# A change to a kernel

A Trainium2 kernel in raw Bass. Each change is traced through the code before it is run; then its result is given, and at the end why.

## The inputs

From the reference program:

~~~python
D_MODEL = 1024
BATCH = 1
SEQ = 512
DEPTH = 2
MEM_LEN = 256
Q_BLOCK = 128
MAX_GROUPS = 8
N_BRANCHES = 4
BRANCH_WIDTH = 256
MLA_HEADS = 4
MLA_NOPE = 64
MLA_ROPE = 32
MLA_V = 64
MLA_Q_RANK = 384
MLA_KV_RANK = 256
ROPE_THETA = 10000.0
SB_HEADS = 4
SB_HEAD_DIM = 64
FOX_HEADS = 4
FOX_HEAD_DIM = 64
MEM_HEADS = 4
MEM_HEAD_DIM = 64
MERGE_RANK = 128
RMS_EPS = 1e-6
LN_EPS = 1e-5
DEEPNORM_ALPHA = (2 * DEPTH) ** 0.25
DEEPNORM_BETA = (8 * DEPTH) ** -0.25
IN_SPLITS = (
    MLA_Q_RANK,
    MLA_KV_RANK,
    MLA_ROPE,
    3 * SB_HEADS * SB_HEAD_DIM,
    3 * FOX_HEADS * FOX_HEAD_DIM,
    FOX_HEADS,
    MEM_HEADS * MEM_HEAD_DIM,
    N_BRANCHES * BRANCH_WIDTH,
    MERGE_RANK,
)
IN_WIDTH = sum(IN_SPLITS)
HEAD_DIM = 64
GRID_W = 64
NQ_A = 4
NKV_A = 2
NQ_B = 4
NKV_B = 2
NH_C = 4
NQ_D = 4
NKV_D = 2
DIFF_DIM = HEAD_DIM // 2
BRANCH_W = 4 * HEAD_DIM
D_MIX = 4 * BRANCH_W
WINDOW = 128
NA_KH = 8
NA_KW = 16
EPS = 1e-6
NEG_INF = -1e30
_drawn_inputs = setup_inputs
def setup_inputs(seed=0):
    out = dict(first_inputs(seed))
    for name, value in second_inputs(seed + 1).items():
        if name != "x":
            out[name + "_2"] = value
    return out
def setup_inputs(seed=0):
    import zlib
    import numpy as np
    out = dict(_drawn_inputs(seed))
    spreads = {}
    factors = {'mem': 5.462,
     'mla_q_norm': 8.0,
     'mla_w_qb': 4.766,
     'mla_kv_norm': 8.0,
     'mla_w_kvb': 3.329,
     'fox_forget_bias': 3.524,
     'w_mem_kv': 5.187,
     'norm_g_2': 4.154,
     'qn_a_2': 8.0,
     'kn_a_2': 8.0,
     'sink_b_2': 8.0,
     'rpb_c_2': 8.0,
     'lam_q2_2': 4.734,
     'lam_k2_2': 8.0,
     'subln_d_2': 8.0,
     'final_g_2': 2.779}
    for name, (base, spread) in spreads.items():
        noise = np.random.default_rng([zlib.crc32(name.encode()), seed]).standard_normal(out[name].shape)
        drawn = base * np.exp(spread * noise) if base else spread * noise
        out[name] = __import__('jax').numpy.asarray(drawn.astype(out[name].dtype))
    for name, factor in factors.items():
        out[name] = (out[name] * factor).astype(out[name].dtype)
    return out
~~~

## The kernel

This version passes the check below. Parts that the changes do not touch are left out, as marked.

~~~python
from contextlib import ExitStack
import numpy as np
import concourse.bass as bass
import concourse.mybir as mybir
F32 = mybir.dt.float32
F32R = mybir.dt.float32r
I32 = mybir.dt.int32
ALU = mybir.AluOpType
ACT = mybir.ActivationFunctionType
AXX = mybir.AxisListType.X
P = 128
S = 512
D = 1024
# ... lines 14 to 18 left out
CONST_COLS = {}
# ... lines 20 to 91 left out
        self.sem, self.n, self.todo, self.seen, self.serial = sem, 0, [], {}, False
    def wait(self, tokens):
        for t in tokens:
            if t is None:
                continue
            if isinstance(t, (list,)):
                self.wait(t)
                continue
            sem, value = t
            if self.seen.get(id(sem), 0) < value:
                self.seen[id(sem)] = value
                self.todo.append(("w", sem, value))
    def op(self, fn, *after, inc=True):
        self.wait(after)
        if self.serial and self.n:
            self.wait([(self.sem, self.n)])
        if inc:
            self.n += 1
        self.todo.append(("i", fn, self.sem if inc else None))
        return (self.sem, self.n) if inc else None
    def dma(self, out, in_, sem, *after, slow=False):
        self.wait(after)
        sem[1] += 16
        s = sem[0]
        self.todo.append(("i", lambda e: e.dma_start(out, in_, allow_slow_non_contiguous=slow).then_inc(s, 16), None))
        return (s, sem[1])
# ... lines 118 to 127 left out
        self.ap, self.free, self.busy = ap, [], False
# ... lines 129 to 131 left out
    def take(self):
        for _ in self.bufs:
            b = self.bufs[self.i % len(self.bufs)]
            self.i += 1
            if not b.busy:
                break
        assert not b.busy
        b.busy = True
        was, b.free = b.free, []
        return b, was
    @staticmethod
    def give(b, *tokens):
        b.busy = False
        b.free = list(tokens)
# ... lines 146 to 149 left out
def build(nc, ctx, a, out):
    def sb(name, shape, dt=F32):
        return ctx.enter_context(nc.sbuf_tensor(name, shape, dt))
    def semaphore(name):
        return ctx.enter_context(nc.semaphore(name))
    PE, DV, AC, PL, SP = (Queue(semaphore(f"s_{n}")) for n in ("pe", "dve", "act", "pool", "sp"))
    PL.serial = True
    nsem = [0]
    def dsem():
        nsem[0] += 1
        return [semaphore(f"d{nsem[0]}"), 0]
    cst = sb("cst", [P, CONSTS.shape[1]])
    xh, xl = sb("xh", [P, 8, S], F32R), sb("xl", [P, 8, S], F32R)
    yh, yl = sb("yh", [P, 8, S], F32R), sb("yl", [P, 8, S], F32R)
    wr = sb("wr", [P, 2, 2048])
    wh, wl = sb("wh", [P, 2, 2048], F32R), sb("wl", [P, 2, 2048], F32R)
    setA = sb("setA", [P, 5120])
    setB = sb("setB", [P, 4096])
# ... lines 168 to 170 left out
    tmpz, nwt = sb("tmpz", [P, S]), sb("nwt", [P, S])
    tbias = sb("tbias", [P, 2, 896])
    tabs = sb("tabs", [P, 2, S])
    par = sb("par", [P, 96])
    small = sb("small", [P, 24, 4])
    fwh, fwl = sb("fwh", [P, 8, 36], F32R), sb("fwl", [P, 8, 36], F32R)
    banks = [ctx.enter_context(nc.psum_tensor(f"pb{i}", [P, S], F32)) for i in range(8)]
    def C(name, p0=0, p1=P):
        lo, hi = CONST_COLS[name]
        return cst[p0:p1, lo:hi]
# ... lines 181 to 184 left out
    SC = Ring([b[:, :] for b in banks[2:5]])
    TR = Ring([b[:, :] for b in banks[5:7]])
    OB = Ring([b[:, :] for b in banks[7:8]])
    TM = Ring([tmp[:, i, :] for i in range(3)])
    TA = Ring([tmp[:, i, :] for i in range(3, 6)])
    ALL = Ring([])
    ALL.bufs = G.bufs + SC.bufs + TR.bufs + OB.bufs
    GR = [ALL]
# ... lines 193 to 195 left out
    U = Ring([u[:, 0, :, :], u[:, 1, :, :]])
# ... lines 197 to 199 left out
        return nc.dram_tensor(name, (S, D), F32, kind="Internal").ap().rearrange("(t p) c -> p t c", p=P)
    def act(out_, in_, f, *after, scale=1.0, bias=None, accum=None):
        b = C("zero", 0, in_.shape[0]) if bias is None else bias
        kw = {} if accum is None else {"accum_out": accum}
        return AC.op(lambda e: e.activation(out_, in_, f, bias=b, scale=scale, **kw), *after)
    def copy(E, out_, in_, *after):
        if E is AC:
            return AC.op(lambda e: e.copy(out_, in_), *after)
        return E.op(lambda e: e.tensor_copy(out_, in_), *after)
    def tt(E, out_, x, y, op, *after):
        return E.op(lambda e: e.tensor_tensor(out_, x, y, op), *after)
    def ts(E, out_, x, s1, s2, op0, op1, *after):
        if op1 is None:
            return E.op(lambda e: e.tensor_scalar(out_, x, s1, None, op0), *after)
        return E.op(lambda e: e.tensor_scalar(out_, x, s1, s2, op0, op1), *after)
    def stt(out_, x, s, y, op0, op1, *after):
        return DV.op(lambda e: e.scalar_tensor_tensor(out_, x, s, y, op0, op1), *after)
    def mm(out_, l, r, start, stop, *after, inc=None, skip=False):
        return PE.op(lambda e: e.matmul(out_, l, r, start=start, stop=stop, skip_group_check=skip), *after,
                     inc=stop if inc is None else inc)
    def trans(out_, in_, n, *after, inc=False):
        return PE.op(lambda e: e.transpose(out_, in_, C("ident", 0, n)), *after, inc=inc)
    d_c = dsem()
    n_head = CONST_COLS["ones"][0]
    t_cst = SP.dma(cst[:, 0:n_head], a["consts"][:, 0:n_head], d_c)
    for q in (PE, DV, AC, PL):
        q.wait([t_cst])
    d_par = dsem()
    with_col = {}
    ncol = [0]
    def param(name, n, src, p0=0, p1=P):
        if name not in with_col:
# ... lines 232 to 271 stand in the diff
        return z
    specs = []
    def wspec(name, kc, cols, pieces):
        specs.append((name, kc, cols, pieces))
    def rows(src):
        return src.rearrange("(k p) c -> p k c", p=P)
    def win(l, c0, c1, name):
        wspec(name, 8, c1 - c0, [((0, 8), (0, c1 - c0), rows(a["w_in"][l][:, c0:c1]))])
    def build_specs():
# ... lines 281 to 304 left out
        for l in range(2):
# ... lines 306 to 317 left out
            for m in range(5):
                c = slice(256 * m, 256 * m + 256) if m < 4 else slice(0, D)
                pieces = []
                for b in (range(3) if m < 4 else (3,)):
# ... lines 322 to 325 left out
                    else:
                        for s in range(2):
# ... lines 328 to 334 stand in the diff
    loaded, halved, used = {}, {}, {}
    def wload():
# ... lines 337 to 340 left out
        name, kc, cols, pieces = specs[j]
        v = wr[:, j % 2, 0:kc * cols].rearrange("p (k c) -> p k c", k=kc)
        for pc in pieces:
            (k0, k1), (c0, c1), src = pc[0:3]
            p0, p1 = pc[3] if len(pc) > 3 else (0, P)
            t = SP.dma(v[p0:p1, k0:k1, c0:c1], src, wsem[j % 2], *(halved[j - 2] if j >= 2 else []))
# ... lines 347 to 353 left out
        name, kc, cols, _ = specs[j]
# ... lines 355 to 358 left out
    def tick():
        if not parts_due:
            return
        j, c0, c1 = parts_due.pop(0)
        r, h_, l_ = (x[:, j % 2, c0:c1] for x in (wr, wh, wl))
        t1 = copy(AC, h_, r, loaded[j], *(used[j - 2] if j >= 2 else []))
        t2 = tt(PL if (c0 // 512) % 2 else DV, l_, r, h_.bitcast(F32), ALU.subtract, t1, loaded[j])
        halved[j] += [t1, t2]
        if not parts_due:
            wload()
    def wnext(name):
        i = st["i"]
        assert specs[i][0] == name, (specs[i][0], name)
        if i == 0:
            wsplit()
        while parts_due:
            tick()
        wsplit()
        st["i"] += 1
        _, kc, cols, _ = specs[i]
        n = kc * cols
        return (i, wh[:, i % 2, 0:n].rearrange("p (k c) -> p k c", k=kc),
                wl[:, i % 2, 0:n].rearrange("p (k c) -> p k c", k=kc), halved[i])
    def wdone(w, t):
        used[w[0]] = [t]
# ... lines 384 to 393 left out
    def drain(g):
        while True:
            try:
                next(g)
            except StopIteration as e:
                return e.value
    def gemm_fm(w, cols, act_h, act_l, ks, after, N=S):
        b, was = GR[0].take()
        M = cols.stop - cols.start
        _, h_, l_, tw = w
        pairs = [(h_[:, k, cols], l_[:, k, cols], act_h[:, k, 0:N], act_l[:, k, 0:N]) for k in ks]
        ps = b.ap[0:M, 0:N]
        t = yield from three(ps, pairs, was, tw, after)
        return b, ps, t
    def gemm_tok(w, tile, cols, act_h, act_l, ks, after, b=None, was=None, off=0):
        _, h_, l_, tw = w
        if b is None:
            b, was = GR[0].take()
        tl = slice(128 * tile, 128 * tile + 128)
        n = cols.stop - cols.start
        ps = b.ap[:, off:off + n]
        pairs = [(act_h[:, k, tl], act_l[:, k, tl], h_[:, k, cols], l_[:, k, cols]) for k in ks]
        t = yield from three(ps, pairs, was, tw, after)
        return b, ps, t
    def split(hout, lout, src, *after, el=None):
        t1 = copy(AC, hout, src, *after)
        t2 = tt(el or DV, lout, src, hout.bitcast(F32), ALU.subtract, t1, *after)
        return [t1, t2]
# ... lines 422 to 428 left out
        t2 = tt(DV, x, rs, rs, ALU.mult, *after)
# ... lines 430 to 432 left out
    def rsqrt_wide(out_, v, dim, after, was):
        t = rsqrt_from(out_, v, 1.0 / dim, "eps6", after, was)
        nb, nwas = TN.take()
        x = nb.ap
        t = tt(DV, x, out_, out_, ALU.mult, t, nwas)
        t = stt(x, v, dim * 1e-6, x, ALU.add, ALU.mult, t)
        t = ts(DV, x, x, -0.5 / dim, 1.5, ALU.mult, ALU.add, t)
        t = tt(DV, out_, out_, x, ALU.mult, t)
        Ring.give(nb, t)
        return t
    def gate(w, ah, al, after):
        ub, was = U.take()
        out_t, held = [], []
# ... lines 446 to 457 left out
        ub.ready = out_t
        wdone(w, (PE.sem, PE.n))
        yield ub
    def run_gen(g):
        last = None
        for x in g:
# ... lines 464 to 470 stand in the diff
            for item in list(later):
                t = item[0].pop(0)()
                if not item[0]:
                    if t is not None:
                        item[1](t)
                    later.remove(item)
# ... lines 477 to 485 left out
        def b_stage(h):
# ... lines 487 to 519 left out
            for n_, (j, s_, a_, b_) in enumerate(plan_):
                end = n_ == len(plan_) - 1
                t = mm(ob.ap[64 * s_:64 * s_ + 64, a_ - 256 * s_:b_ - 256 * s_], vblk(h, j),
                       tb.ap[:, 512 * j + a_:512 * j + b_], s_ not in begun,
# ... lines 524 to 530 stand in the diff
            yield from a_stage(h)
            if prev is not None:
# ... lines 533 to 538 stand in the diff
            W = 128 * (hi - lo)
            sbk, swas = SC.take()
# ... lines 541 to 652 left out
    y_free = []
    ydone = []
# ... lines 655 to 659 left out
        GR[0] = G
        n = m = r = 0
        for _ in main:
# ... lines 663 to 668 left out
        GR[0] = ALL
        for _ in fill:
# ... lines 671 to 675 left out
    def to_features(tile, ntile, ntoks, dh, dl, after, gain=None):
# ... lines 677 to 696 left out
        for half in range(2):
# ... lines 698 to 708 left out
    def advance(gens):
        for g in reversed(gens):
            next(g, None)
# ... lines 712 to 723 left out
        t2 = rsqrt_from(rs, ag[:, 1:2], 1.0, "eps5", t)
        yield
        t2 = newton(rs, ag[:, 1:2], 1.0, 1e-5, s[:, 27:29], t2)
# ... lines 727 to 735 left out
    def rms(i, src_t, gain, t_gain, dst, keep):
# ... lines 737 to 739 left out
        t = act(prob[:, 0, 0:1024], x, ACT.Square, src_t[i], (AC.sem, AC.n), accum=ss)
        t = ts(DV, ms, ss, 1.0 / D, None, ALU.mult, None, t)
        t2 = rsqrt_from(rs, ms, 1.0, "eps6", t)
        yield
        t2 = newton(rs, ms, 1.0, 1e-6, s[:, 33:35], t2)
        keep[i] = stt(dst, x, rs, gain, ALU.mult, ALU.mult, t2, t_gain)
        yield
    d_sp, d_c2 = dsem(), dsem()
# ... lines 748 to 753 stand in the diff
    for i in range(4):
        for _ in tile_features(i, xres[:, i, :], xh, xl, t_xload[i]):
            pass
    t_xs, t_new = list(t_new), []
    PR.bufs[1].free = PT.bufs[0].free = [(PE.sem, PE.n)]
# ... lines 759 to 763 left out
    d_mkv = dsem()
    t_mkv = []
    def project_mem():
# ... lines 767 to 771 left out
        PR.bufs[0].free = [(PE.sem, PE.n)]
        for l in (1, 0):
            for n in range(2):
# ... lines 775 to 781 left out
                for c in range(2):
                    if n == 0:
                        b, ps, t = drain(gemm_fm(w, slice(128 * c, 128 * c + 128), yh, yl, range(8), t_ms, N=256))
# ... lines 785 to 800 left out
    y_free = []
    qA = setA[:, 0:2048].rearrange("p (c s) -> p c s", c=4)
    kA = setA[:, 2048:4096].rearrange("p (c s) -> p c s", c=4)
# ... lines 804 to 809 left out
    def proj_fm(w, dst, scale, xt, free, ready, tz=None):
# ... lines 811 to 827 left out
    def proj_tok(w, dst, xt, free, ready):
# ... lines 829 to 834 left out
        wdone(w, (PE.sem, PE.n))
    def rope(src, n, rot, ct, st_, dst, after, free, tab_t, scale=None):
        b, was = GR[0].take()
        t = mm(b.ap[0:n, :], C(rot, 0, n)[:, 0:n], src, True, True, was, after)
        tb, twas = TM.take()
        t = tt(DV, tb.ap[0:n, :], b.ap[0:n, :], st_, ALU.mult, t, twas, tab_t)
        Ring.give(b, t)
        t2 = tt(DV, src, src, ct, ALU.mult, after, tab_t, t)
        outs = []
        for d, p0 in dst:
# ... lines 845 to 850 left out
    d_res = dsem()
    d_st = dsem()
    t_store = None
    mrh, mrl = sb("mrh", [P, S], F32R), sb("mrl", [P, S], F32R)
    d_fw, d_z = dsem(), dsem()
    fw_free = []
    freeA, freeB = [], []
    t_xready = t_xs
# ... lines 859 to 875 stand in the diff
        magic = float(1.5 * 2 ** 23)
        for shift in (1 << 22, 1 << 11, 1):
            per = TWO_PI * shift
            parts, rest = [], per
# ... lines 880 to 891 left out
        t1 = act(sin1, ang, ACT.Sin, t)
        t2 = act(red, ang, ACT.Sin, t, scale=0.5)
# ... lines 894 to 899 stand in the diff
            t = ts(DV, lam[:, l:l + 1], lam[:, l:l + 1], -1.0, -li, ALU.mult, ALU.add, t)
# ... lines 901 to 907 stand in the diff
        rB = []
        w = wnext("mq")
        for _ in proj_fm(w, qB, 0.125, t_xready, freeB, rB):
# ... lines 911 to 919 stand in the diff
        rB += t_mkv
# ... lines 921 to 925 left out
        att = attention(range(4), mem_range, sa, lambda h, j: mv[:, j, 64 * h:64 * h + 64],
                        out_gated(6, u3, lambda h: (h // 2, h % 2)), rB)
# ... lines 928 to 996 stand in the diff
                b, was = GR[0].take()
                def vcols(v, k):
                    return v[:, k, :].rearrange("p (h r c) -> p h r c", h=4, r=2)[:, :, 1, :]
                tl = slice(128 * i, 128 * i + 128)
# ... lines 1001 to 1006 left out
            wdone(w, (PE.sem, PE.n))
            box["yfree"] = (PE.sem, PE.n)
# ... lines 1009 to 1013 left out
        freeB = [(PE.sem, PE.n)] + box["ok"]
# ... lines 1015 to 1021 left out
        y_free = y_free + [box["yfree"]]
# ... lines 1023 to 1029 left out
        box = {}
        def gate_into(name):
            for x in gate(wnext(name), xh, xl, t_xready):
# ... lines 1033 to 1043 stand in the diff
        ucur = box["u"]
        sa = stick_a(lambda h, i: qB[:, h // 2, 128 * i:128 * i + 128],
                     lambda h, lo, hi: kB[:, h, 128 * lo:128 * hi], rB)
        att = attention(range(4), causal, sa, lambda h, j: vB[:, j, 64 * h:64 * h + 64],
                        out_gated(2, box["u"], lambda h: (h // 2, h % 2)), rB)
        rA = []
# ... lines 1050 to 1063 stand in the diff
                      was, th, t2, t_xready)
            fw_free[:] = [t]
            (zb, w1), (eb, w2) = TM.take(), TM.take()
            z, e_ = zb.ap[0:36, :], eb.ap[0:36, :]
            tz = ts(DV, z, ps, pcol(f"fb{l}", 0, 0, 36), None, ALU.add, None, t, w1)
# ... lines 1069 to 1092 left out
        freeB = [(PE.sem, PE.n)]
# ... lines 1094 to 1101 left out
        def merge_r():
# ... lines 1103 to 1107 left out
            wdone(w, (PE.sem, PE.n))
            yield
        macc = setB[:, :].rearrange("p (m s) -> p m s", m=8)
        t_macc = {}
        def merge_term(m, n, w, k0, cols, yt, first):
# ... lines 1113 to 1121 left out
            t2 = yield from three(b.ap[:, :], [(h_[:, k0 + k, cols], l_[:, k0 + k, cols], yh[:, 2 * n + k, :],
                                                yl[:, 2 * n + k, :]) for k in range(2)], was, tw, yt)
            dst = macc[:, m, :] if first else sg
# ... lines 1125 to 1131 stand in the diff
        def merge_most(yt):
            for m in range(8):
# ... lines 1134 to 1137 left out
                wdone(w, (PE.sem, PE.n))
# ... lines 1139 to 1141 left out
        freeA = [(PE.sem, PE.n)]
# ... lines 1143 to 1154 left out
        for m in range(8):
            if m % 4 == 0:
                w = wnext("mgb")
            drain(merge_term(m, 2, w, 0, slice(128 * (m % 4), 128 * (m % 4) + 128), ydone, False))
# ... lines 1159 to 1164 left out
        y_free = [(PE.sem, PE.n)]
        ydone = []
# ... lines 1167 to 1199 left out
        t_xready = list(t_new)
        for b in PR.bufs + PT.bufs:
            b.free = [(PE.sem, PE.n), t_store, *xn.values(), (AC.sem, AC.n)]
        freeA = [(PE.sem, PE.n), (DV.sem, DV.n), (PL.sem, PL.n)]
        freeB = [(PE.sem, PE.n)]
    rot = {"A": ("rot16", 0), "B": ("rot32", 2), "D": ("rot16", 4)}
    d_tab, d_t = dsem(), [dsem(), dsem()]
    tab_free = [(DV.sem, DV.n)]
    tb_free = [[(PE.sem, PE.n)], [(PE.sem, PE.n)]]
    zraw_free = []
# ... lines 1210 to 1213 left out
    def project(br, qd, kd, vd, free, ready, box, l):
# ... lines 1215 to 1219 left out
        if pair:
            tt_ = load_tabs(br)
            tkz = zeros(kd, free)
        w = wnext(br + "q")
        if not pair:
            yield from proj_fm(w, qd, 0.125, t_xready, free, ready)
# ... lines 1226 to 1263 stand in the diff
        Ring.give(b, t)
        b, was = GR[0].take()
# ... lines 1266 to 1272 left out
    def views(reg, br):
        q = reg[:, 0:1024].rearrange("p (c s) -> p c s", c=2)
        nk, nv = {"A": (2, 128), "B": (2, 128), "C": (4, 256), "D": (4, 128)}[br]
# ... lines 1276 to 1287 stand in the diff
                t_acc[i] = tt(DV, dst, dst, ps, ALU.add, t, tx)
                Ring.give(b, t_acc[i])
                yield
            wdone(w, (PE.sem, PE.n))
    def window(i):
        return (max(0, i - 1), min(4, i + 2))
    def dense(i):
# ... lines 1295 to 1300 stand in the diff
        for _ in project("A", q, k, v, freeA, ready, box, l):
            pass
        for n, (br, reg, _) in enumerate(plan):
            ub, rd = box["u"], list(ready)
            if n < 3:
                nbr, nreg, _ = plan[n + 1]
                ready, box = [], {}
                nq, nk, nv = views(nreg, nbr)
                fill = project(nbr, nq, nk, nv, [(PE.sem, PE.n)], ready, box, l)
            else:
# ... lines 1311 to 1316 stand in the diff
                    mf = lambda h, i, lo, hi: (None, None)
                    sink = None
                else:
                    mf = lambda h, i, lo, hi: (mask_cols("window", 128 * (lo - i + 1), 128 * (hi - i + 1)), None)
                    sink = lambda h, l=l: pcol(f"sink{l}", h)
                sa = softmax_a(lambda h, i, q=q: q[:, h % 2, 128 * i:128 * i + 128],
                               lambda h, lo, hi, k=k: k[:, h // 2, 128 * lo:128 * hi],
                               kr, mf, rd, sink=sink)
# ... lines 1325 to 1351 stand in the diff
                att = attention(c_heads(), dense, sa, lambda h, j, v=v: v[:, j, 64 * h:64 * h + 64],
                                out_gated(4, ub, lambda h: (h // 2, h % 2)), rd)
            else:
                sa = diff_a(lambda h, i, c, q=q: q[:, h % 2, 128 * i:128 * i + 128],
                            lambda h, c, k=k: k[:, 2 * (h // 2) + c, :], l, rd)
                def out_diff(h, ob, t):
# ... lines 1358 to 1363 left out
                    if s == 0:
# ... lines 1365 to 1383 stand in the diff
        used_all = (PE.sem, PE.n)
        t_g = AC.dma(grow, bcast(a["norm_g_2"], 1, D) if l == 0 else bcast(a["final_g_2"].unsqueeze(0), 0, D), d_res,
# ... lines 1386 to 1392 stand in the diff
                yield from rms(i, xf, grow, t_g, setB[:, D * i:D * i + D], xn)
# ... lines 1394 to 1396 left out
        stored, late = {}, []
# ... lines 1398 to 1404 stand in the diff
            late.append(last_tile(i))
            advance(late)
        wdone(w, (PE.sem, PE.n))
        y_free = [(PE.sem, PE.n)]
        ydone = []
# ... lines 1410 to 1416 left out
        if l == 0:
# ... lines 1418 to 1421 left out
            for b in PR.bufs + PT.bufs:
                b.free = [(PE.sem, PE.n), t_store, (DV.sem, DV.n), (AC.sem, AC.n)]
        else:
            SP.wait([stored[3]])
# ... lines 1426 to 1441 left out
def bcast(src, l, n, p=P):
    row = src[l:l + 1, 0:n]
    return bass.AP(row.tensor, row.offset, [[0, p], [1, n]])
# ... lines 1445 to 1465 left out
~~~

## The check

Each version is built for the chip and then run in the instruction-level simulator with its race detector on. The run must end, and the outputs must be finite and agree with the reference within bounds. A version can fail by a data race, a semaphore race, a deadlock, NaN or inf, wrong values, a read of memory that it has not written, or a refusal by the build. The simulator fills memory that was never written with NaN and refuses most reads of bytes that still belong to an earlier tile.

## Change 1, to the kernel above

~~~diff
--- before.py
+++ after.py
@@ -232,40 +232,18 @@
             with_col[name] = (ncol[0], n)
             ncol[0] += n
         c0 = with_col[name][0]
-        return AC.dma(par[p0:p1, c0:c0 + n], src, d_par, slow=True)
+        return SP.dma(par[p0:p1, c0:c0 + n], src, d_par, slow=True)
     def pcol(name, k=0, p0=0, p1=P, n=1):
         c0 = with_col[name][0] + k
         return par[p0:p1, c0:c0 + n]
-    t_pz = DV.op(lambda e: e.memset(par[:, :], 0.0))
-    AC.wait([t_pz])
-    for l in range(2):
-        param(f"qn{l}", 3, a["mla_q_norm"][l].rearrange("(k p) -> p k", p=P))
-        param(f"kvn{l}", 2, a["mla_kv_norm"][l].rearrange("(k p) -> p k", p=P))
-        for p0 in (0, 32):
-            param(f"fb{l}", 1, a["fox_forget_bias"][l].rearrange("(p o) -> p o", o=1), p0, p0 + 4)
-        for p0 in (0, 64):
-            param(f"qna{l}", 1, a["qn_a_2"][l].rearrange("(p o) -> p o", o=1), p0, p0 + 64)
-            param(f"kna{l}", 1, a["kn_a_2"][l].rearrange("(p o) -> p o", o=1), p0, p0 + 64)
-            param(f"sub{l}", 1, a["subln_d_2"][l].rearrange("(p o) -> p o", o=1), p0, p0 + 64)
-        t_par = param(f"sink{l}", 4, bcast(a["sink_b_2"], l, 4))
-    lamt = setA[:, 2816:3072].rearrange("p (l f c) -> p l f c", l=2, f=4)
-    d_lam = dsem()
-    for l in range(2):
-        for f, nm in enumerate(("lam_q1_2", "lam_k1_2", "lam_q2_2", "lam_k2_2")):
-            t_lam = AC.dma(lamt[:, l, f, :], bcast(a[nm], l, 32), d_lam)
     lam, sub, qna8 = sb("lam", [P, 2]), sb("sub", [P, 2]), sb("qna8", [P, 2])
     ls = sb("ls", [P, 8])
-    pi = setA[0:96, 0:512].bitcast(I32)
-    d_pos = dsem()
-    t_pos = AC.dma(pi, bcast(a["positions"], 0, S, 96), d_pos)
     def tables_of(name):
         AC.todo.append(("i", lambda e: e.preload_act_table_set(name), None))
     zrow = setA[0:60, 2560:2816].rearrange("p (l c) -> p l c", l=2)
     zscr = nc.dram_tensor("zscr", (2, 60, 64, P), F32, kind="Internal").ap()
     d_zi, d_zo = dsem(), dsem()
-    t = PL.op(lambda e: e.memset(zrow[:, :, :], 0.0))
-    for l in range(2):
-        ti = AC.dma(zrow[:, l, 48:79], a["rpb_c_2"][l].rearrange("h r c -> (h r) c"), d_zi, t)
+    t_zr = PL.op(lambda e: e.memset(zrow[:, :, :], 0.0))
     def spread_bias():
         for l in range(2):
             z = AC.dma(zscr[l], zrow[:, l, :].unsqueeze(1).to_broadcast([60, 64, P]), d_zo, ti)
@@ -328,7 +306,7 @@
                             pieces.append(((k0, k0 + 2), (0, n),
                                            blk[128 * s:128 * s + 128, :].rearrange("(k p) c -> p k c", p=64),
                                            (64 * s, 64 * s + 64)))
-                wspec("wo2", *((6, 256) if m < 4 else (2, D)), pieces)
+                wspec("wo2a" if m < 4 else "wo2b", *((6, 256) if m < 4 else (2, D)), pieces)
     build_specs()
     wsem = [dsem(), dsem()]
     st = {"i": 0, "split": 0, "load": 0}
@@ -464,7 +442,7 @@
             if x is not None:
                 last = x
         return last
-    def attention(heads, keyrange, stage_a, vblk, emit_out, qkv_ready):
+    def attention(heads, keyrange, stage_a, vblk, emit_out, qkv_ready, closing=None):
         pend = {}
         later = []
         def advance():
@@ -524,7 +502,9 @@
                        not any(q_[1] == s_ for q_ in plan_[n_ + 1:]), pt_t[j], owas, qkv_ready, skip=True, inc=end)
                 begun.add(s_)
             Ring.give(tb, t)
-            emit_out(h, ob, t)
+            rest = emit_out(h, ob, t)
+            if rest:
+                later.append((rest, lambda t: None))
             yield
         prev = None
         for h in heads:
@@ -533,6 +513,10 @@
                 yield from b_stage(prev)
             prev = h
         yield from b_stage(prev)
+        if closing:
+            closing()
+        while later:
+            advance()
     def softmax_a(qf, kf, keyrange, maskf, ready, extra=None, sink=None, scale=1.0):
         def f(h, i, dst, was):
             lo, hi = keyrange(i)
@@ -748,6 +732,28 @@
     t_xload = [SP.dma(xres[:, i, :], a["x"][0][128 * i:128 * i + 128, :], dsem()) for i in range(4)]
     wload()
     wload()
+    pi = setA[0:96, 0:512].bitcast(I32)
+    d_pos = dsem()
+    t_pos = SP.dma(pi, bcast(a["positions"], 0, S, 96), d_pos)
+    t_pz = DV.op(lambda e: e.memset(par[:, :], 0.0))
+    SP.wait([t_pz])
+    for l in range(2):
+        param(f"qn{l}", 3, a["mla_q_norm"][l].rearrange("(k p) -> p k", p=P))
+        param(f"kvn{l}", 2, a["mla_kv_norm"][l].rearrange("(k p) -> p k", p=P))
+        for p0 in (0, 32):
+            param(f"fb{l}", 1, a["fox_forget_bias"][l].rearrange("(p o) -> p o", o=1), p0, p0 + 4)
+        for p0 in (0, 64):
+            param(f"qna{l}", 1, a["qn_a_2"][l].rearrange("(p o) -> p o", o=1), p0, p0 + 64)
+            param(f"kna{l}", 1, a["kn_a_2"][l].rearrange("(p o) -> p o", o=1), p0, p0 + 64)
+            param(f"sub{l}", 1, a["subln_d_2"][l].rearrange("(p o) -> p o", o=1), p0, p0 + 64)
+        t_par = param(f"sink{l}", 4, bcast(a["sink_b_2"], l, 4))
+    lamt = setA[:, 2816:3072].rearrange("p (l f c) -> p l f c", l=2, f=4)
+    d_lam = dsem()
+    for l in range(2):
+        for f, nm in enumerate(("lam_q1_2", "lam_k1_2", "lam_q2_2", "lam_k2_2")):
+            t_lam = SP.dma(lamt[:, l, f, :], bcast(a[nm], l, 32), d_lam)
+    for l in range(2):
+        ti = SP.dma(zrow[:, l, 48:79], a["rpb_c_2"][l].rearrange("h r c -> (h r) c"), d_zi, t_zr)
     t_tail = SP.dma(cst[:, n_head:], a["consts"][:, n_head:], d_c2)
     memt = prob[:, 0, :].rearrange("p (t c) -> p t c", t=2)
     t_m = SP.dma(memt, a["mem"][0].rearrange("(t p) c -> p t c", p=P), d_sp)
@@ -859,17 +865,6 @@
     grow = setA[:, 4 * D:5 * D]
     cos1, sin1 = tabs[0:96, 0, :], tabs[0:96, 1, :]
     def first_tables():
-        for q in (DV, AC, PL):
-            q.wait([t_par])
-        lam_last = []
-        for l in range(2):
-            li = 0.8 - 0.6 * float(np.exp(-0.3 * l))
-            for f in range(2):
-                t = tt(DV, lamt[:, l, 2 * f, :], lamt[:, l, 2 * f, :], lamt[:, l, 2 * f + 1, :], ALU.mult, t_lam)
-                t = DV.op(lambda e, l=l, f=f: e.tensor_reduce(ls[:, 2 * l + f:2 * l + f + 1], lamt[:, l, 2 * f, :],
-                                                              AXX, ALU.add), t)
-            lam_last.append((l, li, t))
-        t_lamred = t
         pos, ang, kk, red = (setA[0:96, 512 * i:512 * (i + 1)] for i in (1, 2, 3, 4))
         t = copy(DV, pos, pi, t_pos)
         t = ts(DV, ang, pos, C("invf", 0, 96), None, ALU.mult, None, t)
@@ -894,6 +889,19 @@
         t = tt(DV, red, red, red, ALU.mult, t2)
         t_rope = ts(DV, cos1, red, -2.0, 1.0, ALU.mult, ALU.add, t, t1)
         tables_of("natural_log_exp_and_others")
+        return t_rope
+    def lambdas():
+        for q in (DV, AC, PL):
+            q.wait([t_par])
+        lam_last = []
+        for l in range(2):
+            li = 0.8 - 0.6 * float(np.exp(-0.3 * l))
+            for f in range(2):
+                t = tt(DV, lamt[:, l, 2 * f, :], lamt[:, l, 2 * f, :], lamt[:, l, 2 * f + 1, :], ALU.mult, t_lam)
+                t = DV.op(lambda e, l=l, f=f: e.tensor_reduce(ls[:, 2 * l + f:2 * l + f + 1], lamt[:, l, 2 * f, :],
+                                                              AXX, ALU.add), t)
+            lam_last.append((l, li, t))
+        t_lamred = t
         t = act(ls[:, 0:4], ls[:, 0:4], ACT.Exp, t_lamred)
         for l, li, _ in lam_last:
             t = tt(DV, lam[:, l:l + 1], ls[:, 2 * l:2 * l + 1], ls[:, 2 * l + 1:2 * l + 2], ALU.subtract, t)
@@ -901,7 +909,8 @@
             t = ts(DV, sub[:, l:l + 1], pcol(f"sub{l}"), 1.0 - li, None, ALU.mult, None, t)
             t = ts(DV, qna8[:, l:l + 1], pcol(f"qna{l}"), 0.125, None, ALU.mult, None, t)
         t_lamdone = t
-        return t_rope, t_lamred, t_lamdone
+        return t_lamdone
+    rope1 = first_tables()
     for l in range(2):
         if l == 0:
             t_z = spread_bias()
@@ -911,9 +920,9 @@
             pass
         u3 = run_gen(gate(wnext("g3"), xh, xl, t_xready))
         if l == 0:
-            rope1, t_lamred, t_lamdone = first_tables()
+            project_mem()
+            t_lamdone = lambdas()
             freeA += [rope1, t_z]
-            project_mem()
             y_free = [(PE.sem, PE.n)]
             for q in (PE, DV, PL):
                 q.wait([t_tail])
@@ -928,69 +937,90 @@
         rA = []
         box = {}
         def mla_proj():
-            srcs = [("cq0", 0), ("cq0", 128), ("cq1", 0), ("cq1", 128), ("ckr", 0)]
-            cur = None
-            raws = []
-            for n, (nm, c0) in enumerate(srcs):
-                if cur is None or cur[0] != nm:
-                    cur = (nm, wnext(nm))
-                b, ps, t = yield from gemm_fm(cur[1], slice(c0, c0 + 128), xh, xl, range(8), t_xready)
-                raw = (setB[:, 1024 + 512 * n:1536 + 512 * n] if n < 3 else
-                       setA[:, 512 * (n - 3):512 * (n - 3) + 512])
-                t = copy(DV, raw, ps, t, freeB if n < 3 else freeA)
+            nh, nl = yh, yl
+            raws, sq = [], []
+            def take_tile(w, c0):
+                b, ps, t = yield from gemm_fm(w, slice(c0, c0 + 128), xh, xl, range(8), t_xready)
+                n = len(raws)
+                raw = setB[:, 1024 + 512 * n:1536 + 512 * n]
+                t = copy(DV, raw, ps, t, freeB)
                 Ring.give(b, t)
-                raws.append((raw, t))
-                if nm != "ckr" and c0 == 128:
-                    wdone(cur[1], (PE.sem, PE.n))
+                raws.append(raw)
+                tb, twas = TM.take()
+                sq.append((tb, act(tb.ap, raw, ACT.Square, t, twas)))
                 yield
-            b, ps, t = yield from gemm_fm(cur[1], slice(64, 160), xh, xl, range(8), t_xready)
-            kp = setA[0:96, 1024:1536]
-            t_kp = copy(AC, kp, ps, t, freeA)
-            Ring.give(b, t_kp)
-            wdone(cur[1], (PE.sem, PE.n))
-            yield
-            nh, nl = yh, yl
-            ok = []
-            for grp, gname, dim in (((0, 1, 2), f"qn{l}", 384), ((3, 4), f"kvn{l}", 256)):
+            def normed(grp, gname, dim):
                 b, was = GR[0].take()
-                tls = []
                 for n in grp:
-                    tb, twas = TM.take()
-                    t = act(tb.ap, raws[n][0], ACT.Square, raws[n][1], twas)
+                    tb, t = sq[n]
                     t = mm(b.ap[:, :], C("ones"), tb.ap, n == grp[0], n == grp[-1], t, was, inc=True)
                     Ring.give(tb, t)
                 tb, twas = TM.take()
                 t = rsqrt_wide(tb.ap, b.ap, dim, t, twas)
                 Ring.give(b, t)
+                ok = []
                 for n in grp:
-                    r = raws[n][0]
+                    r = raws[n]
                     t2 = stt(r, r, pcol(gname, n - grp[0]), tb.ap, ALU.mult, ALU.mult, t)
-                    tl = split(nh[:, n, :], nl[:, n, :], r, t2, y_free, el=PL)
-                    ok += tl
+                    ok += split(nh[:, n, :], nl[:, n, :], r, t2, y_free, el=PL)
                 Ring.give(tb, t2)
-                yield
-            box["ok"] = list(ok)
-            outs = rope(kp, 96, "rot16", cos1, sin1, [(kA[64:96, h, :], 64) for h in range(4)], t_kp, freeA, rope1)
-            rA.extend(outs)
+                return ok
+            w = wnext("cq0")
+            yield from take_tile(w, 0)
+            yield from take_tile(w, 128)
+            wdone(w, (PE.sem, PE.n))
+            w = wnext("cq1")
+            yield from take_tile(w, 0)
+            b, ps, t3 = yield from gemm_fm(w, slice(128, 256), xh, xl, range(8), t_xready)
+            wdone(w, (PE.sem, PE.n))
+            okq = normed((0, 1, 2), f"qn{l}", 384)
+            raw = setB[:, 2560:3072]
+            t = copy(DV, raw, ps, t3, freeB)
+            Ring.give(b, t)
+            raws.append(raw)
+            tb, twas = TM.take()
+            sq.append((tb, act(tb.ap, raw, ACT.Square, t, twas)))
+            yield
+            w = wnext("ckr")
+            yield from take_tile(w, 0)
+            b, ps, t = yield from gemm_fm(w, slice(64, 160), xh, xl, range(8), t_xready)
+            kp = setB[0:96, 3584:4096]
+            t_kp = copy(AC, kp, ps, t, freeB)
+            Ring.give(b, t_kp)
+            wdone(w, (PE.sem, PE.n))
+            okv = normed((3, 4), f"kvn{l}", 256)
             yield
             w = wnext("qb")
-            for h in range(4):
-                b, ps, t = yield from gemm_fm(w, slice(96 * h, 96 * h + 96), nh, nl, range(3), ok)
-                tb, twas = TM.take()
-                q = tb.ap[0:96, :]
-                t = copy(DV, q, ps, t, twas)
-                Ring.give(b, t)
-                outs = rope(q, 96, "rot16", cos1, sin1, [(qA[0:96, h, :], 0)], t, ok + [t_kp] + outs, rope1)
-                Ring.give(tb, *outs)
+            held = None
+            outs = []
+            for h in range(5):
+                if h < 4:
+                    b, ps, t = yield from gemm_fm(w, slice(96 * h, 96 * h + 96), nh, nl, range(3), okq)
+                    tb, twas = TM.take()
+                    t = copy(DV, tb.ap[0:96, :], ps, t, twas)
+                    Ring.give(b, t)
+                    tick()
+                if h == 0:
+                    outs = rope(kp, 96, "rot16", cos1, sin1, [(kA[64:96, j, :], 64) for j in range(4)], t_kp, freeA,
+                                rope1)
+                else:
+                    hb, ht = held
+                    outs = rope(hb.ap[0:96, :], 96, "rot16", cos1, sin1, [(qA[0:96, h - 1, :], 0)], ht, freeA, rope1)
+                    Ring.give(hb, *outs)
                 rA.extend(outs)
+                if h == 0:
+                    box["ok"] = okq + okv + outs
+                held = (tb, t)
                 yield
             wdone(w, (PE.sem, PE.n))
             w = wnext("kvb")
+            ok = okv
             for h in range(4):
                 b, ps, t = yield from gemm_fm(w, slice(128 * h, 128 * h + 64), nh[:, 3:5, :], nl[:, 3:5, :], range(2), ok)
                 t = copy(AC, kA[0:64, h, :], ps, t, freeA)
                 Ring.give(b, t)
                 rA.append(t)
+                tick()
                 yield
             _, wh_, wl_, tw = w
             for i in range(4):
@@ -1033,11 +1063,26 @@
                 if x is not None:
                     box["u"] = x
                 yield
+        fox_w = []
+        def fox_weights():
+            tb, twas = TM.take()
+            foxw = tb.ap[:, 0:288].rearrange("p (k c) -> p k c", k=8)
+            tz = DV.op(lambda e: e.memset(tb.ap[:, 0:288], 0.0), twas)
+            for p0 in (0, 32):
+                t = SP.dma(foxw[:, :, p0:p0 + 4], rows(a["w_in"][l][:, 2208:2212]), d_fw, tz, slow=True)
+            for _ in range(4):
+                yield
+            th = copy(AC, fwh[:, :, :], foxw, t, tz, fw_free)
+            t2 = tt(DV, fwl[:, :, :], foxw, fwh[:, :, :].bitcast(F32), ALU.subtract, th, t)
+            Ring.give(tb, th, t2)
+            fox_w.extend([th, t2])
+            yield
         def lazily(name, f, *args):
             yield from f(wnext(name), *args)
         interleave(att, chain(lazily("sbq", proj_fm, qB, 0.125, t_xready, freeB, rB),
                               lazily("sbk", proj_fm, kB, None, t_xready, freeB, rB),
                               lazily("sbv", proj_tok, vB, t_xready, freeB, rB),
+                              fox_weights(),
                               gate_into("g1")), SH["mla"])
         freeA = [(PE.sem, PE.n)]
         Ring.give(ucur, (DV.sem, DV.n))
@@ -1050,14 +1095,7 @@
         box = {}
         def fox_gates():
             box["z"] = [zeros(qA, freeA), zeros(kA, freeA)]
-            tb, twas = TM.take()
-            foxw = tb.ap[:, 0:288].rearrange("p (k c) -> p k c", k=8)
-            tz = DV.op(lambda e: e.memset(tb.ap[:, 0:288], 0.0), twas)
-            for p0 in (0, 32):
-                t = SP.dma(foxw[:, :, p0:p0 + 4], rows(a["w_in"][l][:, 2208:2212]), d_fw, tz, slow=True)
-            th = copy(AC, fwh[:, :, :], foxw, t, tz, fw_free)
-            t2 = tt(DV, fwl[:, :, :], foxw, fwh[:, :, :].bitcast(F32), ALU.subtract, th, t)
-            Ring.give(tb, th, t2)
+            th, t2 = fox_w
             b, was = GR[0].take()
             ps = b.ap[0:36, :]
             t = yield from three(ps, [(fwh[:, k, :], fwl[:, k, :], xh[:, k, :], xl[:, k, :]) for k in range(8)],
@@ -1125,7 +1163,8 @@
             t = stt(dst, sg, 1.0, b.ap, ALU.add, ALU.mult, t, t2, freeB if first else None)
             Ring.give(b, t)
             if not first:
-                t = tt(PL, macc[:, m, :], macc[:, m, :], sg, ALU.add, t, t_macc[m])
+                E = DV if n == 2 and m % 2 else PL
+                t = tt(E, macc[:, m, :], macc[:, m, :], sg, ALU.add, t, t_macc[m])
             Ring.give(tb, t)
             t_macc[m] = t
             tick()
@@ -1226,38 +1265,59 @@
             yield from proj_fm(wnext("Ck"), kd, None, t_xready, free, ready)
             yield from proj_tok(wnext("Cv"), vd, t_xready, free, ready)
             return
-        qscale = {"A": 1.0, "B": 0.125, "D": float(32 ** -0.5)}[br]
-        for n in range(3):
-            if n == 2:
-                wdone(w, (PE.sem, PE.n))
-                w = wnext(br + "kv")
-                b, ps, t = yield from gemm_fm(w, slice(0, 128), xh, xl, range(8), t_xready)
-            else:
-                b, ps, t = yield from gemm_fm(w, slice(128 * n, 128 * n + 128), xh, xl, range(8), t_xready)
-            tb, twas = TM.take()
+        qscale = {"A": None, "B": 0.125, "D": float(32 ** -0.5)}[br]
+        sides = []
+        def beside(g):
+            while True:
+                try:
+                    next(g)
+                except StopIteration as e:
+                    return e.value
+                for x in list(sides):
+                    if next(x, x) is x:
+                        sides.remove(x)
+                yield
+        def behind(n, tb, t, sqb, tsq):
             raw = tb.ap
-            t = ts(DV, raw, ps, 1.0 if n == 2 else qscale, None, ALU.mult, None, t, twas)
-            Ring.give(b, t)
-            if br == "A":
-                sb_, swas = TM.take()
-                t1 = act(sb_.ap, raw, ACT.Square, t, swas)
-                b, was = GR[0].take()
-                t1 = mm(b.ap, C("bones"), sb_.ap, True, True, t1, was)
-                t1 = rsqrt_wide(sb_.ap, b.ap, 64, t1, None)
-                Ring.give(b, t1)
-                g = pcol(f"kna{l}") if n == 2 else qna8[:, l:l + 1]
-                t = stt(raw, raw, g, sb_.ap, ALU.mult, ALU.mult, t1, t, t_lamdone)
-                Ring.give(sb_, t)
             if n == 2:
                 z = 128 // kd.shape[1]
                 dst = [(kd[z * r:z * r + z, r, :], z * r) for r in range(kd.shape[1])]
             else:
                 dst = [(qd[:, n, :], 0)]
-            ready.extend(rope(raw, P, rot[br][0], tabs[:, 0, :], tabs[:, 1, :], dst, t, [free, tkz], tt_))
-            Ring.give(tb, ready[-1])
-            tab_free[:] = [ready[-1]]
+            if br != "A":
+                outs = rope(raw, P, rot[br][0], tabs[:, 0, :], tabs[:, 1, :], dst, t, [free, tkz], tt_)
+            else:
+                t2, = rope(raw, P, rot[br][0], tabs[:, 0, :], tabs[:, 1, :], [(raw, 0)], t, None, tt_)
+                b, was = GR[0].take()
+                t1 = mm(b.ap, C("bones"), sqb.ap, True, True, tsq, was)
+                t1 = rsqrt_wide(sqb.ap, b.ap, 64, t1, None)
+                Ring.give(b, t1)
+                outs = [tt(DV, d, raw[p0:p0 + d.shape[0], :], sqb.ap[p0:p0 + d.shape[0], :], ALU.mult, t1, t2, free,
+                           tkz) for d, p0 in dst]
+                Ring.give(sqb, outs[-1])
+            ready.extend(outs)
+            Ring.give(tb, outs[-1])
+            tab_free[:] = [outs[-1]]
             yield
-        b, ps, t = yield from gemm_fm(w, slice(128, 256), xh, xl, range(8), t_xready)
+        for n in range(3):
+            if n == 2:
+                wdone(w, (PE.sem, PE.n))
+                w = wnext(br + "kv")
+            c0 = 128 * (n % 2)
+            b, ps, t0 = yield from beside(gemm_fm(w, slice(c0, c0 + 128), xh, xl, range(8), t_xready))
+            tb, twas = TM.take()
+            sqb = tsq = None
+            if br == "A":
+                sqb, swas = TM.take()
+                tsq = act(sqb.ap, ps, ACT.Square, t0, swas)
+                g = pcol(f"kna{l}") if n == 2 else qna8[:, l:l + 1]
+            else:
+                g = 1.0 if n == 2 else qscale
+            t = ts(DV, tb.ap, ps, g, None, ALU.mult, None, t0, twas, t_lamdone)
+            Ring.give(b, t, tsq)
+            sides.append(behind(n, tb, t, sqb, tsq))
+            yield
+        b, ps, t = yield from beside(gemm_fm(w, slice(128, 256), xh, xl, range(8), t_xready))
         wdone(w, (PE.sem, PE.n))
         tb, twas = TM.take()
         t = copy(AC, tb.ap, ps, t, twas)
@@ -1276,12 +1336,23 @@
         v0 = 1024 + 512 * nk
         return (q, reg[:, 1024:v0].rearrange("p (c s) -> p c s", c=nk),
                 reg[:, v0:v0 + 4 * nv].rearrange("p (t c) -> p t c", t=4))
+    def wo2_part(w, i, m, k, yt, b=None):
+        _, h_, l_, tw = w
+        was = None
+        if b is None:
+            b, was = ALL.take()
+        tl, c = slice(128 * i, 128 * i + 128), slice(512 * m, 512 * m + 512)
+        ya, yb = yh[:, 6 + k, tl], yl[:, 6 + k, tl]
+        mm(b.ap, ya, h_[:, k, c], k == 0, False, was, tw, yt)
+        mm(b.ap, ya, l_[:, k, c], False, False)
+        t = mm(b.ap, yb, h_[:, k, c], False, k == 1)
+        return b, t
     xacc = setA[:, 0:4 * D].rearrange("p (t c) -> p t c", t=4)
     t_acc = {}
     def out_partial(yt, free):
         tx = AC.dma(xacc, x_scr[-1], d_res, free, t_store)
         for m in range(4):
-            w = wnext("wo2")
+            w = wnext("wo2a")
             for i in range(4):
                 b, ps, t = yield from gemm_tok(w, i, slice(0, 256), yh, yl, range(6), yt)
                 dst = xacc[:, i, 256 * m:256 * m + 256]
@@ -1295,6 +1366,15 @@
         return (0, 4)
     for l in range(2):
         freeA, freeB = [(PE.sem, PE.n), (DV.sem, DV.n)], [(PE.sem, PE.n)]
+        def load_bias(h):
+            base = (l * 60 + h * 15) * 8192 + 63
+            for half in range(2):
+                src = bass.AP(zscr.tensor, base + (1 - half) * 8192, [[127, 64], [8192, 14], [1, 64]])
+                t = SP.dma(tbias[64 * half:64 * half + 64, h % 2, :].rearrange("p (j c) -> p j c", j=14),
+                           src, d_t[h % 2], tb_free[h % 2], t_z)
+            dst = tbias[:, h % 2, :].rearrange("p (j c) -> p j c", j=14)
+            cm = C("cmask").unsqueeze(1).to_broadcast([P, 14, 64])
+            return tt(PL, dst, dst, cm, ALU.add, t)
         plan = [("A", setA, freeA), ("B", setB, freeB), ("C", setA, None), ("D", setB, None)]
         ready, box = [], {}
         q, k, v = views(setA, "A")
@@ -1311,6 +1391,8 @@
                 fill = out_partial(list(ydone), [(PE.sem, PE.n)])
             def place_pair(h):
                 return (h % 2, h // 2)
+            if br == "B":
+                bias_ready = {h: load_bias(h) for h in range(2)}
             if br in "AB":
                 kr = dense if br == "A" else window
                 if br == "A":
@@ -1325,27 +1407,14 @@
                 att = attention(range(4), kr, sa, lambda h, j, v=v: v[:, j, 64 * (h // 2):64 * (h // 2) + 64],
                                 out_gated(2 * n, ub, place_pair), rd)
             elif br == "C":
-                tloaded = {}
-                def bias_of(h):
-                    if h not in tloaded:
-                        base = (l * 60 + h * 15) * 8192 + 63
-                        for half in range(2):
-                            src = bass.AP(zscr.tensor, base + (1 - half) * 8192, [[127, 64], [8192, 14], [1, 64]])
-                            t = SP.dma(tbias[64 * half:64 * half + 64, h % 2, :].rearrange("p (j c) -> p j c", j=14),
-                                       src, d_t[h % 2], tb_free[h % 2], t_z)
-                        dst = tbias[:, h % 2, :].rearrange("p (j c) -> p j c", j=14)
-                        cm = C("cmask").unsqueeze(1).to_broadcast([P, 14, 64])
-                        tloaded[h] = tt(PL, dst, dst, cm, ALU.add, t)
-                    return tloaded[h]
                 def mf(h, i, lo, hi):
-                    t = bias_of(h)
-                    if i == 3 and h < 3:
-                        tb_free[(h + 1) % 2] = tb_free[(h + 1) % 2]
-                    return tbias[:, h % 2, 64 * (6 - 2 * i):64 * (6 - 2 * i) + 512], t
+                    return tbias[:, h % 2, 64 * (6 - 2 * i):64 * (6 - 2 * i) + 512], bias_ready[h]
                 def c_heads():
                     for h in range(4):
                         yield h
-                        tb_free[h % 2] = [(DV.sem, DV.n)]
+                        if h < 2:
+                            tb_free[h] = [(DV.sem, DV.n)]
+                            bias_ready[h + 2] = load_bias(h + 2)
                 sa = softmax_a(lambda h, i, q=q: q[:, h // 2, 128 * i:128 * i + 128],
                                lambda h, lo, hi, k=k: k[:, h, :],
                                dense, mf, rd)
@@ -1365,19 +1434,31 @@
                         return
                     tb, twas = TA.take()
                     t1 = act(tb.ap, tmpz[:, :], ACT.Square, t, twas)
-                    b, was = GR[0].take()
-                    t1 = mm(b.ap, C("bones"), tb.ap, True, True, t1, was)
-                    t1 = rsqrt_wide(tb.ap, b.ap, 64, t1, None)
-                    Ring.give(b, t1)
-                    t1 = stt(tmpz[:, :], tmpz[:, :], sub[:, l:l + 1], tb.ap, ALU.mult, ALU.mult, t1)
-                    t1 = tt(DV, tmpz[:, :], tmpz[:, :], ub.ap[:, c, :], ALU.mult, t1, ub.ready)
-                    Ring.give(tb, t1)
-                    tl = split(yh[:, 6 + c, :], yl[:, 6 + c, :], tmpz[:, :], t1, y_free)
-                    zraw_free[:] = tl
-                    ydone.extend(tl)
+                    def scaled():
+                        b, was = GR[0].take()
+                        t = mm(b.ap, C("bones"), tb.ap, True, True, t1, was)
+                        t = rsqrt_wide(tb.ap, b.ap, 64, t, None)
+                        Ring.give(b, t)
+                        t = stt(tmpz[:, :], tmpz[:, :], sub[:, l:l + 1], tb.ap, ALU.mult, ALU.mult, t)
+                        t = tt(DV, tmpz[:, :], tmpz[:, :], ub.ap[:, c, :], ALU.mult, t, ub.ready)
+                        Ring.give(tb, t)
+                        tl = split(yh[:, 6 + c, :], yl[:, 6 + c, :], tmpz[:, :], t, y_free)
+                        zraw_free[:] = tl
+                        y_last[c] = tl
+                    return [lambda: None, scaled]
+                y_last = {}
+                first = {}
+                def closing():
+                    first["w"] = wnext("wo2b")
+                    GR[0] = ALL
+                    for i in range(3):
+                        for m in range(2):
+                            first[i, m] = wo2_part(first["w"], i, m, 0, y_last[0])
                 att = attention((0, 2, 1, 3), dense, sa, lambda h, j, v=v: v[:, j, 64 * (h // 2):64 * (h // 2) + 64],
-                                out_diff, rd)
+                                out_diff, rd, closing)
             interleave(att, fill, SH[br])
+            if br == "C":
+                tb_free = [[(DV.sem, DV.n)], [(DV.sem, DV.n)]]
             Ring.give(ub, (DV.sem, DV.n))
             if n < 3:
                 q, k, v = nq, nk, nv
@@ -1386,7 +1467,7 @@
                      used_all)
         xn, xf, t_new = {}, {}, []
         scr = scratch("x3") if l == 0 else out[0].rearrange("(t p) c -> p t c", p=P)
-        w = wnext("wo2")
+        w = first["w"]
         def last_tile(i):
             if l == 0:
                 stored[i] = SP.dma(scr[:, i, :], xres[:, i, :], d_st, xf[i])
@@ -1398,7 +1479,9 @@
         for i in range(4):
             for m in range(2):
                 c = slice(512 * m, 512 * m + 512)
-                b, ps, t = drain(gemm_tok(w, i, c, yh[:, 6:8, :], yl[:, 6:8, :], range(2), ydone))
+                b, t = first.get((i, m)) or wo2_part(w, i, m, 0, y_last[0])
+                b, t = wo2_part(w, i, m, 1, y_last[1], b)
+                ps = b.ap
                 t = tt(DV, xres[:, i, c], xacc[:, i, c], ps, ALU.add, t, used_all, t_acc[i])
                 Ring.give(b, t)
             xf[i] = t
~~~

### Trace

1. The hunks, in order.
- `param` DMAs go from AC to SP; the `par`, `lamt`, `pi` and `zrow` loads are removed at the top.
- `wo2` becomes `wo2a`/`wo2b`.
- `attention` gains `closing`, deferred `rest` and a final drain of `later`.
- The loads return on SP after two `wload()`, on `d_pos`, `d_par`, `d_lam`, `d_zi`.
- `first_tables` is split; `lambdas` takes the `t_par` waits; `rope1` runs before the loop.
- `mla_proj`: all raws in `setB`, `kp` at `setB[0:96, 3584:4096]`, squares held in TM.
- `fox_weights` moves into the MLA filler (`d_fw`, TM).
- The merge add runs on DV for n == 2 and odd m.
- `project`: `beside`/`behind`; ACT Square and DV `ts` both read `ps`.
- `wo2_part`, `load_bias` (`d_t`, `tbias`), `scaled`, `closing`, final loop.

2. Moved loads. `SP.wait([t_pz])` precedes every `param`. `t_par` is the last DMA on `d_par`: per layer 2+2+6+1 = 11 DMAs, 22 × 16 = 352, the full count. `t_lam` is 8 × 16 = 128 and `ti` is 32, both full. The Trainium skill, "DMA: Bandwidth & Descriptors", says only the full count on a semaphore means that all data landed. `spread_bias` waits on `ti`, which is bound before the call. `first_tables` reads `pi` (wait `t_pos`) and constants, and no `pcol`. `lambdas` holds the `t_par` waits at l = 0, before `mla_proj` reads `pcol(gname)`. The regions `pi` 0:512, `pos..red` 512:2560, `zrow` 2560:2816 and `lamt` 2816:3072 are disjoint. The column of `invf` relative to `n_head` is left out; the old call also stood before `q.wait([t_tail])`, so no wait is lost.

3. Does a write to `kA` (setA 2048:4096) overtake `lambdas`' reads of `lamt`? `freeA` holds `rope1` and `t_z` only. Before, `rope1` was a later DV token than `t_lamred`; now it is an earlier one. The ACT copy into `kA[0:64, h]` follows the Exp that waited `t_lamred`, so ACT is covered. The rope writes to `kA[64:96, 1, :]` (2560:3072) wait on a DV product of `kp`, a higher DV count than the `tensor_reduce`. The writer engine is left out, but the token chain passes through that later DV instruction.

4. `mla_proj` TM count (3 buffers). Tiles n = 0, 1, 2 take all three for `sq`. `normed((0,1,2))` gives each back after its `mm` and then takes one for the rsqrt. Raw 3 takes one, n = 4 takes a second, and `normed((3,4))` returns both. In the head loop at h ≥ 1: `held`, the new `tb` and rope's buffer make 3. At h = 4, `held` and rope make 2. The assertion holds provided the attention running alongside uses TA, and those lines are left out. Raw columns: n = 0..4 cover 1024:3584, `raw = setB[:, 2560:3072]` matches n = 3, and `kp` is 3584:4096. The same region held raws 0–2 with `freeB` before; whether `mv` or the memory keys lie in 2560:4096 is left out.

5. Banks in `mla_proj`: G is banks 0–1 during `interleave`. The `t3` bank is held while `normed` takes the other, giving 2 of 2. `freeB` carries `box["ok"] = okq + okv + outs`, which covers the raws and `kp`. The qA writes no longer alias raws, so `freeA` suffices.

6. `fox_weights`. Both DMAs wait `tz`; `t` is 32 (then 64), the full count. `fw_free` orders `fwh` against the previous layer's matmuls. The layer 2 DMAs wait on `tz`, which follows `t2` on DV, so the counts do not mix. `fox_w` is rebuilt for each l.

7. Merge add on DV: it waits `t` and `t_macc[m]`, and `tb` is returned with its token. This one closes at once.

8. `project`, branch A, n = 0. `t0` is the PE stop token for bank b. Then:
`tsq = act(sqb.ap, ps, ACT.Square, t0, swas)`
`t = ts(DV, tb.ap, ps, g, None, ALU.mult, None, t0, twas, t_lamdone)`
Does anything order these two reads? ACT waits `t0` and `swas`. DV waits `t0`, `twas` and `t_lamdone`; `tsq` is not among them. `twas` is the release of a different TM buffer from earlier work, so it cannot include `tsq`, which was issued only just now. Both engines are released by the same PE increment and read `ps` = `b.ap[0:128, 0:512]`, one bank and all four quadrants. The Trainium skill, "PSUM — Partial Sum Buffer", states that any two engines on one bank × quadrant collide, a ScalarE read against a VectorE read included, with an error and wrong data. The removed code squared `raw` in SBUF after `t`, so only DV read the bank. `Ring.give(b, t, tsq)` orders the next writer only, not the two readers. The same pair recurs at n = 1, n = 2 and l = 1. This is an unordered bank conflict, fixed by the printed lines.

9. TM count in that loop. At n = 0 `tb` and `sqb` are held (2). During the n = 1 gemm, `beside` advances `behind(0)` at the first yield of `three`: rope takes the third buffer, and then `sqb` and `tb` are given back. That leaves all 3 free for n = 1, provided `three` yields, and its body is left out. Banks: gemm 1 plus rope's 1, given back before `bones` takes one, is 2 of 2. In `behind`, the final `tt` reads `raw[p0:]` and `sqb.ap[p0:]` from the same start partition. The gain is applied before the rope and the per-head rsqrt after it; the rsqrt comes from the unscaled `ps` and is constant over a 64-row head, so it commutes with the rotation.

10. `load_bias`. h = 0, 1 are loaded at B with `tb_free` from `(PE.sem, PE.n)` or the DV token set after C. `c_heads` resumes after `a_stage(h)`, records DV.n and loads h + 2 into slot h. Any mask reads still deferred in `later` at that point are in left-out lines. `d_t[h%2]` steps by 32 per load, and the PL add waits the full value.

11. `scaled` and `closing`. With heads (0, 2, 1, 3), `y_last[0]` is set after two `advance` calls during a later `a_stage`; which head has s == 1 is left out. `closing` takes 6 of 8 banks, and `scaled` for c = 1 takes a seventh in the drain. The `mm` helper gives `inc=stop`, so k = 0 returns None and k = 1 returns the stop token. Each group owns its whole bank with `start` on its first matmul. For i = 3, `wo2_part` opens a fresh bank. `out_partial` finishing its four `wo2a` steps before `wnext("wo2b")` depends on `SH` and `interleave`, both left out.

12. Weighing. Build-time assertions (TM, spec order) are possible only through unseen lines, and the visible counts fit. The early places close on the printed waits. Step 8 shows two engines reading one PSUM bank with no semaphore between them, at the first projection of the second block. The forecast is a data race as a PSUM bank conflict between the ACT Square and the DV `ts` on `ps`.

Verdict before the run: it fails with a data race (chance of passing: 17 in 100).

### Result

The version failed with a data race.

~~~text
PsumBankConflict: PSUM bank conflict (core 0): Activation READ(pb0) and the earlier DVE READ(pb0) both use PSUM bank 0, partitions 0-31, and nothing orders them: the earlier instruction is DVE instruction #1327 and engine Activation is only synchronized with DVE instructions through #1323.
Prior Instruction I-11957 : DVE TensorScalarPtr wait:S[s_pe]>=583 out=[dt.float32@tmp_set+512:[[3072, 128], [1, 512]]] in=[dt.float32@pb0_set:[[512, 128], [1, 512]], dt.float32@qna8_set:[[2, 128], [1, 1]]] op0=AluOpType.mult reverse0=False op1=AluOpType.bypass reverse1=False apply_transpose=False is_tensor_scalar_addr=False is_scalar_tensor_tensor=False is_tensor_tensor_scan=False negate_second_output=False  update:S[s_dve]++1
Current Instruction I-15822 : ACT Activation wait:S[s_pe]>=583 out=[dt.float32@tmp_set+1024:[[3072, 128], [1, 512]]] in=[dt.float32@pb0_set:[[512, 128], [1, 512]], dt.float32@cst_set+132:[[1871, 128], [1, 1]], 1, 0] func=ActivationFunctionType.Square  update:S[s_act]++1
~~~

## Trying a fix

Step 8 found this fault. DVE #1327 is the `ts` into `tb`, the Activation is the Square into `sqb`; both wait only `S[s_pe]>=583` and read pb0, with Activation synchronized through DVE #1323. The `ts` must wait on `tsq`, which is None outside branch A.

~~~diff
--- before.py
+++ after.py
@@ -1314,5 +1314,5 @@
             else:
                 g = 1.0 if n == 2 else qscale
-            t = ts(DV, tb.ap, ps, g, None, ALU.mult, None, t0, twas, t_lamdone)
+            t = ts(DV, tb.ap, ps, g, None, ALU.mult, None, t0, twas, t_lamdone, tsq)
             Ring.give(b, t, tsq)
             sides.append(behind(n, tb, t, sqb, tsq))
~~~

The DV read of `ps` now starts only after the Square has completed, at all three n and both layers; for B and D `tsq` is None and `wait` skips it. No cycle arises, since the Square waits only on `t0` and `swas`, both issued earlier. What remains is what the first fault hid: the bias loads, `beside`, and `closing`, whose neighbours are partly left out. Their visible counts fit, so a pass is likelier than not. Chance of passing: 71 in 100.

The patched version passed the check.

The run confirms that waiting on `tsq` cures the fault: the two reads no longer overlap; the patched version was not run on a chip. One order suffices, so the cause's "must wait on `tsq`" is too strong: the Square could instead wait on the token of `ts`, if issued after it. The other hunks passed only together, which proves none of them alone.

## Why change 1 failed

The rule comes from the Trainium skill, "PSUM — Partial Sum Buffer": two engines on one bank × quadrant collide, a ScalarE read against a VectorE read included. The earlier kernel was protected because its Square read the SBUF copy `raw` after `t`, so DVE alone read that bank. On a chip (not run) that page gives status 1004 and mostly wrong data for colliding readers, so the harm is real whenever the two reads overlap in time.

The trace in hindsight. Step 8 decided it. The `qna8` operand in the message places the pair at n = 0 or 1, likely n = 0. One step slips, without effect: step 9 counts the banks around `bones` as "2 of 2", but within `project` only branch A uses `bones`, and `project("A", ...)` runs outside `interleave`, where `GR[0]` is `ALL`, likely with eight banks. Steps 2, 3, 4, 9, 10 and 11 rested partly on left-out lines (`invf`, rope's writer, the TA ring, `three`, `later`, `SH`). The failing version built and ran, so the TM, bank and `wnext` order assertions held. The patched version keeps those lines, and the `setB`, `kA` and `tbias` doubts raised nothing in the simulator. The trace named no second fault, and the run showed none.

To carry over. When a change makes two of TensorE, ScalarE and VectorE access one PSUM bank × quadrant, check that a wait, direct or through a chain, orders one access after the other has completed. This holds for two reads as well, so two readers that both wait only on the PE token are not ordered.
